# A change to a kernel

A Trainium2 kernel in raw Bass. Each change is traced through the code before it is run; then its result is given, and at the end why.

## The inputs

From the reference program:

~~~python
D_MODEL = 1024
BATCH = 1
SEQ = 512
DEPTH = 1
DEC_BATCH = 8
DEC_SEQ = 8
PAST_LEN = 4096
PAGE_SIZE = 128
EPS = 1e-6
D_FF = ((8 * D_MODEL // 3 + 127) // 128) * 128
GLA_WIDTH = D_MODEL // 2
GLA_HEADS = 4
GLA_DV = GLA_WIDTH // GLA_HEADS
GLA_DK = GLA_DV // 2
GLA_QK_WIDTH = GLA_HEADS * GLA_DK
GLA_GATE_RANK = 16
GLA_TAU = 16.0
GLA_CHUNK = 16
S5_WIDTH = D_MODEL - GLA_WIDTH
S5_P = 16
S5_GROUPS = S5_WIDTH // S5_P
S5_N = 64
S5_DT_MIN = 0.001
S5_DT_MAX = 0.1
MIX_WIDTH = GLA_WIDTH + S5_WIDTH
CROSS_HEADS = 4
CROSS_DH = D_MODEL // CROSS_HEADS
MEM_LEN = 256
IN_SIZES = (GLA_QK_WIDTH, GLA_QK_WIDTH, GLA_WIDTH, GLA_GATE_RANK, GLA_WIDTH, S5_WIDTH)
IN_WIDTH = sum(IN_SIZES)
SPLIT_POINTS = tuple(int(s) for s in np.cumsum(IN_SIZES)[:-1])
kernel_name = "hymba_gla_s5_macaron_decode_step"
~~~

The reference program's inputs, by name, type and shape:

~~~text
x_prompt: float32 [1, 512, 1024]
x_sample: float32 [8, 8, 1024]
state_gla: float32 [1, 8, 4, 64, 128]
state_s5_re: float32 [1, 8, 32, 64]
state_s5_im: float32 [1, 8, 32, 64]
cache_mem_k: float32 [1, 8, 256, 4, 256]
cache_mem_v: float32 [1, 8, 256, 4, 256]
mem_prompt: float32 [1, 256, 1024]
g_ffn1: float32 [1, 1024]
w_ffn1_gu: float32 [1, 1024, 5632]
w_ffn1_down: float32 [1, 2816, 1024]
g_mix: float32 [1, 1024]
w_in: float32 [1, 1024, 2064]
w_gla_gate: float32 [1, 16, 256]
b_gla_gate: float32 [1, 256]
g_gla_out: float32 [1, 128]
s5_lambda_re: float32 [1, 32, 64]
s5_lambda_im: float32 [1, 32, 64]
s5_log_dt: float32 [1, 32]
s5_b_re: float32 [1, 32, 64, 16]
s5_b_im: float32 [1, 32, 64, 16]
s5_c_re: float32 [1, 32, 16, 64]
s5_c_im: float32 [1, 32, 16, 64]
s5_d: float32 [1, 32, 16]
s5_w_glu: float32 [1, 32, 16, 16]
s5_b_glu: float32 [1, 32, 16]
w_out: float32 [1, 1024, 1024]
g_cross: float32 [1, 1024]
g_mem: float32 [1, 1024]
w_cq: float32 [1, 1024, 1024]
w_ckv: float32 [1, 1024, 2048]
w_co: float32 [1, 1024, 1024]
g_ffn2: float32 [1, 1024]
w_ffn2_gu: float32 [1, 1024, 5632]
w_ffn2_down: float32 [1, 2816, 1024]
g_final: float32 [1024]
~~~

## The kernel

This version passes the check below. Parts that the changes do not touch are left out, as marked.

~~~python
import math
from contextlib import ExitStack
import concourse.bass as bass
from concourse import mybir
F32 = mybir.dt.float32
F32R = mybir.dt.float32r
I32 = mybir.dt.int32
ALU = mybir.AluOpType
ACT = mybir.ActivationFunctionType
AX = mybir.AxisListType.X
P = 128
D = 1024
KD = D // P
TP, NB, BT = 512, 8, 8
TS = NB * BT
T = TP + TS
# ... lines 17 to 22 left out
H, DK, DV, RANK = 4, 64, 128, 16
TAU = 16.0
CH = 64
LEVELS = (1, 2, 4, 8, 16, 32)
NCH = TP // CH
G, N5, P5 = 32, 64, 16
# ... lines 29 to 39 left out
C_ID, C_SCAN, C_MASK, C_CHUNK, C_BATCH = 0, P, P + T, P + T + 7 * CH, P + T + 7 * CH + C5P
C_END = C_BATCH + NB
G_FFN1, G_MIX, G_CROSS, G_FFN2, G_FINAL, G_MEM = range(6)
def hymba_kernel(nc, A, O, consts):
    with ExitStack() as ctx:
# ... lines 45 to 50 left out
        def S(name):
            if name not in sems:
                sems[name] = ctx.enter_context(nc.semaphore(name))
            return sems[name]
        cst = sb("cst", [P, C_END])
        ident = cst[:, C_ID:C_ID + P]
# ... lines 57 to 61 left out
        gains = sb("gains", [P, 6, KD])
# ... lines 63 to 65 left out
        Xs = alias("Xs", 2 * KD * T)
        xh = sb("xh", [P, KD, T], F32R)
        xl = sb("xl", [P, KD, T], F32R)
        Hs = alias("Hs", 2 * KD * T)
        yh = sb("yh", [P, KD, T], F32R)
        yl = sb("yl", [P, KD, T], F32R)
        raw = sb("raw", [P, 2, KD * P])
        wh = sb("wh", [P, 2, KD * P], F32R)
        wl = sb("wl", [P, 2, KD * P], F32R)
# ... lines 75 to 78 left out
        gs, us, act = (gua[:, i, :] for i in range(3))
        mst = sb("mst", [P, 6])
        AR = sb("AR", [P, 16 * T + MW])
        PR = AR[:, 0:16 * T].rearrange("p (f t) -> p f t", t=T)
        MM = AR[:, 16 * T:16 * T + MW]
        def view(base, at, *dims):
# ... lines 85 to 87 left out
            v = base[:, at:at + n]
# ... lines 89 to 93 left out
        PS = ctx.enter_context(nc.psum_tensor("PS", [P, 8, 512], F32))
        def bank(b, *dims, at=0, rows=P):
            n = 1
            for d in dims:
                n *= d
            v = PS[0:rows, :, :].rearrange("p b n -> p (b n)")[:, b * 512 + at:b * 512 + at + n]
            if len(dims) == 1:
                return v
            names = "abcd"[:len(dims)]
            return v.rearrange(f"p ({' '.join(names)}) -> p {' '.join(names)}",
                               **{k: d for k, d in zip(names[1:], dims[1:])})
# ... lines 105 to 111 left out
        wgate = view(MM, 8896, H * DK)
        bgate = view(MM, 9152, 2)
        ggla = view(MM, 9154, 1)
        wzg = view(MM, 9168, KD, RANK)
# ... lines 116 to 124 left out
        sm = view(MM, 9296, 15, G)
        x0 = view(MM, 9776, NB, G)
        s1 = view(MM, 10032, NB, G)
        bglu = view(MM, 10288, 4)
        Win = view(Hs, 0, G, P)
        TT = view(Hs, 4096, G, P)
        bU, bV, BV, Bb = (view(AR, 512 * i, G, P5) for i in range(4))
# ... lines 132 to 135 left out
        dd = AR[0:P5, 4416:4416 + G]
# ... lines 137 to 140 left out
        nat = view(MM, 5120, 4, P)
        nat2 = view(MM, 5632, 4, P)
        x0n = view(MM, 6144, 2, P)
        x0sn = view(MM, 6400, 2, P)
# ... lines 145 to 165 left out
        KVN = view(MM, 4096, 2, 2 * D)
        mh = yh[:, :, 0:M]
        ml = yl[:, :, 0:M]
        mnat = view(MM, 4096, 2, D)
        msq = view(MM, 6144, D)
        qT = PR[:, 0:8, :]
        PT = view(AR, 8 * T, H, 2, TP)
        KB = [view(Xs, 4096, 2, D), view(Xs, 6144, 2, D), view(MM, 0, 2, D), view(MM, 2048, 2, D)]
        KBT = view(MM, 8192, KD, M)
        pp = view(Xs, 0, H, M)
        att = view(Xs, 1024, 16)
        os = view(Xs, 1040, 2, M)
        qz = view(Xs, 2048, KD, NB, 4 * BT)
        PTz = view(MM, 4096, 2, H, NB, 4 * BT)
# ... lines 180 to 185 stand in the diff
            groups.append(dict(kind=kind, src=src, n=nblk, K=K, row0=row0, cols=cols, n0=n0, **kw))
        def ffn(which):
            f0 = 0
            for i, nf in enumerate(FGROUPS):
                add("gu", A[f"w_ffn{which}_gu"], 2 * nf, KD, 0, (f0 * P, F + f0 * P, P), f0=f0 + (which - 1) * FT)
                add("down", A[f"w_ffn{which}_down"], KD, nf, f0 * P, (0, P, 2 * P),
# ... lines 192 to 194 left out
        add("proj", A["w_in"], 8, KD, 0, (0, P, 2 * P), f0=0, first=True)
        add("proj", A["w_in"], 8, KD, 0, (D + RANK, D + RANK + P, 2 * P), f0=8)
        add("down", A["w_out"], KD, KD, 0, (0, P, 2 * P), norm=2, half=False)
        add("kv", A["w_ckv"], 16, KD, 0, (0, P, 2 * P))
        add("q", A["w_cq"], KD, KD, 0, (0, P, 2 * P))
        add("down", A["w_co"], KD, KD, 0, (0, P, 2 * P), norm=3, half=False)
        ffn(2)
# ... lines 202 to 207 stand in the diff
        w_lo = S("w_lo")
        mm_done = S("mm_done")
        ps_free = S("ps_free")
# ... lines 211 to 224 left out
                self.n[name] = self.n.get(name, 0) + by
                self.eng.wait_ge(S(name), self.n[name])
        def chunk(t, k):
# ... lines 228 to 270 stand in the diff
                    for n in range(2 * NB):
                        if n < 2:
                            e.wait_ge(mm_done, groups[W_O]["n0"] + 2)
                        elif n < 4:
                            e.wait_ge(S("s_mm"), 4)
                        elif n < 4 + NB:
                            e.wait_ge(S("kbt_mm"), 2 * (n - 4) + 2)
# ... lines 278 to 284 stand in the diff
        def _(e):
            e.memset(mean_d[:], 1.0 / D).then_inc(s_const, 1)
# ... lines 287 to 290 left out
            def sums(m):
# ... lines 292 to 296 left out
                for k in range(KD):
# ... lines 298 to 302 left out
            TTT, TSC = e.tensor_tensor, e.tensor_scalar
# ... lines 304 to 312 left out
            def exp(o, x, k, pw):
# ... lines 314 to 316 left out
                for part in (LN2_HI, LN2_LO):
                    own(TSC(pw, k, -part, None, ALU.mult))
# ... lines 319 to 331 left out
                return t[:, :, j:j + 1].rearrange("p g a -> p (g a)")
            def wide(t, n):
# ... lines 334 to 340 stand in the diff
                mul(dr, dt, lr)
                mul(th, dt, li)
# ... lines 343 to 345 left out
                for part in (PI_A, PI_B, PI_C):
                    own(TSC(t0, t1, -part, None, ALU.mult))
# ... lines 348 to 370 left out
                mul(fr, fr, sm[:, 14, :])
# ... lines 372 to 374 left out
                mul(fi, fi, sm[:, 14, :])
                for w in (1, 2, 4):
                    times(pr[:, :, w + 1:2 * w + 1], pi[:, :, w + 1:2 * w + 1], pr[:, :, 1:w + 1], pi[:, :, 1:w + 1],
                          pr[:, :, w:w + 1].broadcast_to([P, G, w]), pi[:, :, w:w + 1].broadcast_to([P, G, w]),
# ... lines 379 to 381 left out
                own(TSC(bV[0:64], bV[0:64], -1.0, None, ALU.mult))
                tb = view(prep, 0, G, P5)
                mul(Bb, bU, wide(fr, P5))
                mul(tb, bV, wide(fi, P5))
                own(TTT(Bb, Bb, tb, ALU.add))
                mul(BV, bV, wide(fr, P5))
                mul(tb, bU, wide(fi, P5))
                own(TTT(BV, BV, tb, ALU.subtract))
                for out, U, V, p_r, p_i, n, name in ((WT, Bb, BV, prr, pir, L5, "wt_ok"), (CA, cU, cV, pr, pi, L5 + 1, "ca_ok")):
                    for g in range(0, G, 8):
                        gg = slice(g, g + 8)
                        tv = view(AR, 0, 8, n, P5)
                        def over_j(t):
                            return t[:, gg, None, :].broadcast_to([P, 8, n, P5])
                        def over_q(t):
                            return t[:, gg, :][:, :, :, None].broadcast_to([P, 8, n, P5])
# ... lines 398 to 403 left out
                mul(s1, x0, a8r[:, None, :].broadcast_to([P, NB, G]))
                mul(t8, x0s, a8i[:, None, :].broadcast_to([P, NB, G]))
# ... lines 406 to 428 left out
            sums(1)
            e.wait_ge(mm_done, groups[W_IN]["n0"] + 2)
# ... lines 431 to 436 stand in the diff
            mark(TSC(PR[:, 0:2, :], PR[:, 0:2, :], DK ** -0.5, None, ALU.mult), "q_ok")
            e.wait_ge(S("scan_ok"), 1)
# ... lines 439 to 445 left out
            for lv, hs in enumerate(LEVELS):
# ... lines 447 to 470 left out
        def _(e):
# ... lines 472 to 474 left out
            def dense(n, par, K, xa, xb, width=TH, parts=2, ready=None, first_k=0):
# ... lines 476 to 478 left out
                for i in range(K):
# ... lines 480 to 482 left out
                    for wi, (w, x) in enumerate(((wh, xa), (wh, xb), (wl, xa))):
# ... lines 484 to 488 left out
            def dense_group(gi, xa, xb, ready=None, after_first=None, **kw):
                g = groups[gi]
                first = 0
                if ready or after_first:
                    first = 1
# ... lines 494 to 497 left out
                with e.Fori(first, g["n"] // 2) as i:
# ... lines 499 to 501 left out
                mm(bank(b, 512), mean[:], src[:, 0:512])
                return mm(bank(b + 1, T - 512), mean[:], src[:, 512:T])
# ... lines 504 to 513 stand in the diff
                    w = min(P, T - j * P)
                    last = e.transpose(bank(4 + 2 * (k % 2), w, at=j * P), xin[0:w, j, k * P:(k + 1) * P],
                                       ident[0:w, 0:w])
                last.then_inc(S("x_tr"), 1)
            def s5_turn():
                e.wait_ge(S("d_s5"), 16 * 12)
                e.transpose(bank(4, G), nat2[0:G, 0, :], ident[0:G, 0:G])
                e.transpose(bank(4, G, at=G), nat2[0:G, 1, :], ident[0:G, 0:G]).then_inc(S("lam_mm"), 1)
                for j in range(4):
                    last = e.transpose(bank(5, P, at=j * P), nat[:, j, :], ident)
                last.then_inc(S("c_mm"), 1)
                e.wait_ge(S("x0n_in"), 64)
                for j in range(2):
                    e.transpose(bank(6, P, at=j * P), x0n[:, j, :], ident)
                    last = e.transpose(bank(6, P, at=256 + j * P), x0sn[:, j, :], ident)
                last.then_inc(S("x0_mm"), 1)
            def s5_matrices():
                e.wait_ge(S("wt_ok"), 1)
                for r in range(8):
                    if r >= 2:
                        e.wait_ge(S("win_ok"), r - 1)
                    for j in range(4):
                        last = e.transpose(bank(4 + r % 2, P, at=j * P), WT[:, 4 * r + j, :, :].rearrange("p s q -> p (s q)"), ident)
                    last.then_inc(S("win_mm"), 1)
                e.wait_ge(S("ca_ok"), 1)
                for r in range(8):
                    if r >= 2:
                        e.wait_ge(S("kt_ok"), r - 1)
                    for j in range(4):
                        g = 4 * r + j
                        last = mm(bank(6 + r % 2, P, at=j * P, rows=P5), Bb[:, g, :],
# ... lines 545 to 548 left out
            def ffn_pe(first, m):
                done = groups[first]["f0"]
                for i, nf in enumerate(FGROUPS):
                    if i == 0:
                        dense_group(first, xh, xl, ready=(x_lo, 8 * m), after_first=lambda: rms(m))
                    else:
                        dense_group(first + 2 * i, xh, xl)
                    if first == 0 and i == 0:
                        s5_turn()
                    dense_group(first + 2 * i + 1, yh, yl, ready=(hid_lo, done))
# ... lines 559 to 564 left out
            for k in range(KD):
                for j in range(2):
                    last = mm(bank(6 + j, TH, rows=RANK), wzg[:, k, :], h[:, k, j * TH:(j + 1) * TH],
                              start=k == 0, stop=k == KD - 1)
            last.then_inc(S("zg_mm"), 1)
            e.wait_ge(ps_free, groups[W_OUT]["n0"] + 2)
            for s in range(L5):
                if s >= 2:
                    e.wait_ge(S("ut_ok"), s - 1)
                for j in range(4):
                    last = e.transpose(bank(s % 2, P, at=j * P, rows=C5), PR[:, 12 + j, s::L5], ident)
                last.then_inc(S("ut_mm"), 1)
            e.wait_ge(S("ut_ok"), L5)
            for r in range(5):
                if r >= 2:
                    e.wait_ge(S("u2_ok"), r - 1)
                for j in range(7 * r, min(G, 7 * r + 7)):
                    last = e.transpose(bank(2 + r % 2, C5, at=(j % 7) * C5),
                                       UT[:, j, :, :].rearrange("p s q -> p (s q)"), ident[0:C5, 0:C5])
# ... lines 584 to 587 left out
            e.wait_ge(S("d_gla"), 16 * 3)
            for i in range(2):
                for j in range(2):
                    last = mm(bank(2 * i + j, TH), wgate[0:RANK, i * P:(i + 1) * P], zg[0:RANK, j * TH:(j + 1) * TH])
            last.then_inc(S("z_mm"), 1)
            for r in range(5):
                if r >= 2:
                    e.wait_ge(S("d_ok"), r - 1)
                for j in range(7 * r, min(G, 7 * r + 7)):
                    at = (j % 7) * C5
                    mm(bank(4 + 2 * (r % 2), C5, at=at), Win[:, j, :], u2[:, j, :])
                    mm(PS[0:64, 5 + 2 * (r % 2), at:at + C5], Win[:, j, 64:128], u2[:, j, :])
                    last = mm(PS[64:128, 5 + 2 * (r % 2), at:at + C5], Win[:, j, 0:64], u2[:, j, :])
# ... lines 601 to 603 left out
            for r in range(8):
                if r == 4:
                    e.wait_ge(S("d_ok"), 5)
                for j in range(4):
                    g = 4 * r + j
                    mm(bank(r, P, at=j * P, rows=C5), u2[:, g, :], TT[:, g, :], start=j == 0, stop=False, skip_group_check=True)
            e.wait_ge(S("xs_ends"), 2)
            for r in range(8):
                e.wait_ge(S("xs_ok"), r // 4 + 1)
                for j in range(4):
                    g = 4 * r + j
                    last = mm(bank(r, P, at=j * P, rows=C5), XS[:, g, :], CA[:, g, 1:, :].rearrange("p j q -> p (j q)"),
# ... lines 616 to 619 left out
            e.transpose(bank(2, P), s1[:, 0:4, :].rearrange("p b g -> p (b g)"), ident)
            e.transpose(bank(2, P, at=P), s1[:, 4:8, :].rearrange("p b g -> p (b g)"), ident)
            e.transpose(bank(2, P, at=2 * P, rows=G), sm[:, 14, :], ident).then_inc(S("s1_mm"), 1)
# ... lines 623 to 631 left out
            e.wait_ge(S("glu_in"), 16 * 9)
# ... lines 633 to 645 left out
            for r in range(len(LEVELS) + 1):
# ... lines 647 to 663 left out
                if r == 0:
                    e.wait_ge(S("ke_ok"), 1)
                    e.wait_ge(S("vtok_ok"), NT)
                    for j in range(NT):
# ... lines 668 to 670 left out
                        for f in range(2):
                            last = e.transpose(bank(6 + j % 2, P, at=f * P, rows=w), gk[0][:, f, j * P:j * P + w], ident)
# ... lines 673 to 696 left out
            for f in range(2):
                for hh in range(2):
                    hd, a = 2 * f + hh, hh * DK
                    B = 4 * f + 2 * hh
                    for c in range(1, NCH):
                        mm(bank(B, CH, at=c * CH), Sall[a:a + DK, f, c, :], gq[1][a:a + DK, f, c * CH:(c + 1) * CH],
                           start=(c == 1), stop=False, skip_group_check=True)
                    for b in range(NB):
                        t0 = TP + b * BT
                        mm(bank(B, BT, at=t0), S0[a:a + DK, f, b, :], gq[1][a:a + DK, f, t0:t0 + BT],
                           start=(b == 0), stop=False, skip_group_check=True)
                    for j in range(NT):
                        w = min(P, T - j * P)
                        last = mm(bank(B, w, at=j * P), vtok[:, j, hd * DV:(hd + 1) * DV], SC[:, hd, j, 0:w],
# ... lines 711 to 720 left out
            for k in range(KD):
                if k >= 2:
                    e.wait_ge(S("memx_lo"), k - 1)
                for j in range(2):
                    last = e.transpose(bank(4 + k % 2, P, at=j * P), mnat[:, j, k * P:(k + 1) * P], ident)
# ... lines 726 to 728 left out
            for r in range(8):
                if r >= 2:
                    e.wait_ge(S("nat_ok"), r - 1)
                for j in range(4):
                    last = e.transpose(bank(4 + r % 2, P, at=j * P), KVT[:, 4 * (r % 4) + j, (r // 4) * P:(r // 4 + 1) * P], ident)
# ... lines 734 to 737 left out
            def prompt_scores(j):
                for hd in range(H):
                    for f in range(2):
                        last = mm(bank(4 * (1 - j % 2), M, at=hd * M), qT[:, 2 * hd + f, j * P:(j + 1) * P],
# ... lines 742 to 744 left out
            for j in range(4):
# ... lines 746 to 752 left out
                for hd in range(H):
                    for f in range(2):
                        last = e.transpose(bank(6, P, at=(2 * hd + f) * P), pp[:, hd, f * P:(f + 1) * P], ident)
                last.then_inc(S("pt_mm"), 1)
            e.wait_ge(S("pt_ok"), 4)
            for f in range(8):
                if f >= 2:
                    e.wait_ge(S("pv_lo"), f - 1)
                for j in range(2):
                    last = mm(bank(4 + f % 2, TP), KVN[:, j, D + f * P:D + (f + 1) * P], PT[:, f // 2, j, :],
                              start=j == 0, stop=j == 1)
                last.then_inc(S("pv_mm"), 1)
            def turn_keys(b, half):
                if b:
                    e.wait_ge(S(("kbt_a", "kbt_v")[half]), b)
                for f in range(4 * half, 4 * half + 4):
                    for j in range(2):
                        last = e.transpose(bank(0, P, at=f * M + j * P), KB[b % 4][:, j, f * P:(f + 1) * P], ident)
                last.then_inc(S("kbt_mm"), 1)
            def turn_probs(c):
                e.wait_ge(S("p_ok"), 5 + c)
                for j in range(2):
# ... lines 775 to 781 stand in the diff
            for b in range(NB):
                for half in range(2):
                    e.wait_ge(S(("kbt_a", "kbt_v")[half]), b + 1)
# ... lines 785 to 787 left out
                                      KBT[:, 2 * hd + f, :], start=(b % 4 == 0 and f == 0), stop=(b % 4 == 3 and f == 1),
                                      skip_group_check=True)
# ... lines 790 to 796 stand in the diff
            for c in range(2):
                if c:
# ... lines 799 to 805 stand in the diff
                                      KB[b % 4][:, j, hd * CD:(hd + 1) * CD], start=(b % 4 == 0 and j == 0),
                                      stop=(b % 4 == 3 and j == 1), skip_group_check=True)
                    last.then_inc(S("pvs_mm"), 1)
            for c in range(2):
                e.wait_ge(S("os_ok"), c + 1)
                for f in range(2):
                    last = e.transpose(bank(2 + c, P, at=f * P), os[:, c, f * P:(f + 1) * P], ident)
# ... lines 813 to 817 left out
            for j in range(NT):
# ... lines 819 to 821 left out
                for k in range(KD):
                    e.wait_ge(S("yy_ok"), k + 1)
                    last = e.transpose(bank(2 * (j % 2), P, at=k * P, rows=w), yy[:, k, j * P:j * P + w], ident)
                last.then_inc(S("y_tr"), 1)
        @block.scalar
        def _(e):
            mark = Mark(e)
            def conv(gi, i, par):
                n0, K = groups[gi]["n0"], groups[gi]["K"]
                e.wait_ge(raw_in[par], i * 16 + (n0 // 2 * 16 + 16))
                e.wait_ge(mm_done, i * 2 + (n0 + par + 1))
                e.activation(wh[:, par, 0:K * P], raw[:, par, 0:K * P], ACT.Copy).then_inc(w_hi, 1)
            def group(gi, body, hook=None):
                g = groups[gi]
                def step(i, last, hook=None):
                    conv(gi, i, 1)
# ... lines 838 to 840 left out
                    if not last:
                        conv(gi, i + 1, 0)
                    elif gi + 1 < len(groups):
                        conv(gi + 1, 0, 0)
# ... lines 845 to 850 left out
            def norm_in(m, i, par):
                e.wait_ge(acc_ready, i * 2 + (8 * m + par - 1))
                k = i * 2 + par
                if m < 4:
                    e.activation(chunk(xh, k), chunk(h, k), ACT.Copy,
                                 scale=gains[:, gain_of[m], bass.ds(k, 1)]).then_inc(x_hi, 1)
# ... lines 857 to 860 left out
            def ffn(gi, m):
                for i in range(len(FGROUPS)):
                    g, d = groups[gi + 2 * i], groups[gi + 2 * i + 1]
                    def hidden(i, n, par, g=g):
# ... lines 865 to 867 left out
                        else:
                            e.wait_ge(hid, i + (g["f0"] + 1))
                            e.activation(chunk(yh, i), us[:], ACT.Copy).then_inc(hid_hi, 1)
# ... lines 871 to 873 left out
                            norm_in(d["norm"], i, par)
                    group(gi + 2 * i, hidden, hook=(lambda: rms(m)) if i == 0 else None)
# ... lines 876 to 887 stand in the diff
                e.activation(xh[:, k, :], h[:, k, :], ACT.Copy, scale=gains[:, G_FFN1, k:k + 1]).then_inc(x_hi, 1)
# ... lines 889 to 894 stand in the diff
                e.activation(Win[:, 4 * r:4 * r + 4, :], bank(4 + r % 2, 4, P), ACT.Copy).then_inc(S("win_ok"), 1)
            group(W_IN, nothing, hook=lambda: rms(1))
# ... lines 897 to 901 left out
            with nc.allow_non_contiguous_dma(reason="16 columns a row"):
                e.wait_ge(S("tt_zero"), 2)
                for gi in range(8):
                    e.dma_start(wglu[16 * gi:16 * gi + 16, :, 16 * gi:16 * gi + 16],
                                A["s5_w_glu"][0].rearrange("(j g) p q -> g p j q", j=4)[gi]).then_inc(S("glu_in"), 16)
            for s in range(L5):
                e.wait_ge(S("ut_mm"), s + 1)
                e.activation(UT[:, :, s, :], bank(s % 2, G, P5, rows=C5), ACT.Copy).then_inc(S("ut_ok"), 1)
# ... lines 910 to 919 left out
            for r in range(8):
                e.wait_ge(S("y_mm"), r + 1)
                for t in range(2):
                    e.activation(Y2[:, 4 * t:4 * t + 4, 64 * r:64 * r + 64].rearrange("p t (g q) -> p g t q", g=4),
                                 bank(r, 4, L5, P5, rows=C5)[:, :, 4 * t:4 * t + 4, :], ACT.Gelu_apprx_tanh).then_inc(S("y_g"), 1)
            for f in range(4):
# ... lines 926 to 928 left out
                e.activation(sig.rearrange("p (a t) -> p a t", a=2), PS[:, 2 * (f % 2):2 * (f % 2) + 2, 0:TH], ACT.Sigmoid,
                             bias=bglu[:, f:f + 1]).then_inc(S("sig_ok"), 1)
# ... lines 931 to 933 left out
            for a, nm in enumerate(("re", "im")):
                for j in range(2):
                    e.dma_start(O[f"s5_{nm}_s"][0].rearrange("(j b) g n -> j (b g) n", j=2)[j],
                                s1o[:, j, 64 * a:64 * a + 64]).then_inc(s5_out, 16)
                e.dma_start(O[f"s5_{nm}_p"][0, 0], s1o[0:G, 2, 64 * a:64 * a + 64]).then_inc(s5_out, 16)
            e.wait_ge(S("zt_mm"), L5)
            for f in range(2):
                e.dma_start(S0[:, f, :, :], A["state_gla"][0, :, 2 * f:2 * f + 2].rearrange("b q d e -> (q d) b e")).then_inc(S("s0_in"), 16)
            for j in range(NT):
                w = min(P, T - j * P)
                e.wait_ge(S("vtok_mm"), j + 1)
                e.activation(vtok[0:w, j, :], bank(6 + j % 2, 512, rows=w), ACT.Copy).then_inc(S("vtok_ok"), 1)
            e.wait_ge(S("ke_rel"), 2)
            e.activation(ge[0], ge[0], ACT.Exp, scale=1.0 / TAU).then_inc(S("ke_exp"), 1)
            for j in range(NT):
                w = min(P, T - j * P)
                e.wait_ge(S("ktok_mm"), j + 1)
                e.activation(ktok[0:w, j, :], bank(6 + j % 2, 2 * P, rows=w), ACT.Copy).then_inc(S("ktok_ok"), 1)
            for lv, hs in enumerate(LEVELS):
# ... lines 953 to 971 left out
            for hd in range(H):
                e.wait_ge(S("og_ok"), hd + 1)
                e.activation(yh[:, hd, :], us[:] if hd % 2 else act[:], ACT.Copy).then_inc(S("mix_hi"), 1)
# ... lines 975 to 981 left out
            e.dma_start(mnat, A["mem_prompt"][0].rearrange("(j p) d -> p j d", p=P)).then_inc(S("mem_in"), 16)
            def norm2(i, n, par):
# ... lines 984 to 990 stand in the diff
            group(W_OUT, norm2, hook=memory_squares)
            e.wait_ge(mm_done, groups[KV]["n0"] + 2)
            for k in range(KD):
                e.wait_ge(S("memt_mm"), k + 1)
                e.activation(mh[:, k, :], bank(4 + k % 2, M), ACT.Copy, scale=gains[:, G_MEM, k:k + 1]).then_inc(S("memx_hi"), 1)
            group(KV, nothing)
            e.wait_ge(S("nat_ok"), 8)
            for j in range(2):
                for a, nm in enumerate(("mem_k", "mem_v")):
                    e.dma_start(O[nm][0, 0, j * P:(j + 1) * P].rearrange("m h d -> m (h d)"),
                                KVN[:, j, a * D:(a + 1) * D]).then_inc(kv_out, 16)
            group(W_Q, nothing, hook=lambda: rms(2))
            def softmax(r, w):
# ... lines 1004 to 1006 left out
                for hd in range(H):
                    e.activation(pp[0:w, hd, :], bank(4 * (1 - r % 2), H, M, rows=w)[:, hd, :], ACT.Exp, bias=att[0:w, 4 + hd:5 + hd],
# ... lines 1009 to 1046 left out
        def _(e):
            mark = Mark(e)
            TTT, TSC, STT, CP = e.tensor_tensor, e.tensor_scalar, e.scalar_tensor_tensor, e.tensor_copy
            def own(ins):
                mark(ins, "dve_own")
            def conv(gi, i, par):
                n0, K = groups[gi]["n0"], groups[gi]["K"]
                e.wait_ge(w_hi, i * 2 + (n0 + par + 1))
                TTT(wl[:, par, 0:K * P], raw[:, par, 0:K * P], wh[:, par, 0:K * P].bitcast(F32), ALU.subtract).then_inc(w_lo, 1)
            def group(gi, body, hook=None):
                g = groups[gi]
                def step(i, last, hook=None):
                    conv(gi, i, 1)
# ... lines 1060 to 1063 left out
                    if not last:
                        conv(gi, i + 1, 0)
                    elif gi + 1 < len(groups):
                        conv(gi + 1, 0, 0)
# ... lines 1068 to 1078 left out
            def norm_in(m, i, par):
                k = i * 2 + par
                if m < 4:
                    e.wait_ge(x_hi, i * 2 + (8 * m + par + 1))
                    STT(chunk(xl, k), chunk(h, k), gains[:, gain_of[m], bass.ds(k, 1)], chunk(xh, k).bitcast(F32),
# ... lines 1084 to 1103 left out
            def ffn(gi, m):
                for i in range(len(FGROUPS)):
                    g = groups[gi + 2 * i]
                    def hidden(i, n, par, g=g):
# ... lines 1108 to 1111 left out
                        else:
                            TTT(two(us[:]), halves(2), two(R[:]), ALU.mult).then_inc(ps_free, 1)
                            e.wait_ge(ps_free, n + 3)
                            e.wait_ge(g_act, i + (g["f0"] + 1))
                            TTT(us[:], us[:], act[:], ALU.mult).then_inc(hid, 1)
                            e.wait_ge(hid, i + (g["f0"] + 1))
                            e.wait_ge(hid_hi, i + (g["f0"] + 1))
                            TTT(chunk(yl, i), us[:], chunk(yh, i).bitcast(F32), ALU.subtract).then_inc(hid_lo, 1)
                    group(gi + 2 * i, hidden, hook=(lambda: rms(m)) if i == 0 else None)
                    if gi == 0 and i == 0:
# ... lines 1122 to 1128 stand in the diff
                mark(e.reciprocal(sm[:, 14, :], sm[:, 14, :]), "prep_in")
                e.wait_ge(S("c_mm"), 1)
                cc = bank(5, G, P5)
                mark(CP(cU[0:64], cc[0:64]), "prep_in")
                mark(TSC(cU[64:128], cc[64:128], -1.0, None, ALU.mult), "prep_in")
                mark(TSC(cV[0:64], cc[64:128], -1.0, None, ALU.mult), "prep_in")
                mark(TSC(cV[64:128], cc[0:64], -1.0, None, ALU.mult), "prep_in")
                e.wait_ge(S("x0_mm"), 1)
                mark(CP(x0, bank(6, NB, G)), "prep_in")
                mark(CP(x0s, bank(6, NB, G, at=256)), "prep_in")
# ... lines 1139 to 1155 stand in the diff
                e.wait_ge(S("kt_mm"), r + 1)
                mark(CP(Kt[:, 4 * r:4 * r + 4, :], bank(6 + r % 2, 4, P, rows=P5)), "kt_ok")
# ... lines 1158 to 1164 stand in the diff
                    f = i * 2 + (f0 + par)
                    TTT(two(chunk(PR, f)), halves(2 * par), two(R[:]), ALU.mult).then_inc(ps_free, 1)
                return body
# ... lines 1168 to 1173 stand in the diff
            def one_col(t, j):
                return t[:, :, j:j + 1].rearrange("p g a -> p (g a)")
            for r in range(5):
                n = min(G, 7 * r + 7) - 7 * r
                e.wait_ge(S("u2_mm"), r + 1)
                mark(CP(u2[:, 7 * r:7 * r + n, :], bank(2 + r % 2, n, C5)), "u2_ok")
            e.wait_ge(S("z_mm"), 1)
            for i in range(2):
                mark(TSC(two(zb[:, i, :]), halves(2 * i), bgate[:, i:i + 1], None, ALU.add), "z_sb")
# ... lines 1183 to 1200 left out
            for half in range(2):
                gg = slice(16 * half, 16 * half + 16)
                own(CP(zin[64:128, gg], zz[0:64, gg]))
# ... lines 1204 to 1207 left out
            own(TTT(sm[:, 14, :], one_col(zz, C5P - 1), one_col(zin, C5P - 1), ALU.subtract))
            e.sem_inc(S("s1_ok"), 1)
            e.wait_ge(S("s1_mm"), 1)
            own(CP(s1o[:, 0:2, :], bank(2, 2, P)))
            mark(CP(s1o[0:G, 2, :], bank(2, P, at=2 * P, rows=G)), "s1o_ok")
            for j in range(L5):
                e.wait_ge(S("zt_mm"), j + 1)
                mark(CP(zT[:, :, j::L5], bank(4 + j % 2, 4, C5)), "zt_ok")
# ... lines 1216 to 1221 left out
            def against(dst, t0, t1, size, at):
                n = (t1 - t0) // size
                bb = zb[:, :, t0:t1].rearrange("p a (n s) -> p a n s", s=size)
                return TTT(dst[:, :, t0:t1].rearrange("p a (n s) -> p a n s", s=size),
                           bb[:, :, :, at:at + 1].broadcast_to([P, 2, n, size]), bb, ALU.subtract)
# ... lines 1227 to 1237 left out
            def take(r):
                b = 4 * (r % 2)
                e.wait_ge(S("lev_mm"), r + 1)
                own(e.copy_predicated(SCp, level_mask[:, r, :][:, None, None, :].broadcast_to([P, H, 4, CH]),
                                      PS[:, b:b + 4, 0:256].rearrange("p h (j t) -> p h j t", j=4)))
                if r <= 3:
                    own(e.copy_predicated(SCs[0:TS], level_mask[0:TS, r, :][:, None, :].broadcast_to([TS, H, CH]),
# ... lines 1245 to 1247 left out
            for lv, hs in enumerate(LEVELS):
# ... lines 1249 to 1258 left out
            for a in range(2):
                own(CP(SC[a * CH:(a + 1) * CH, :, 0:4, a * CH:(a + 1) * CH], SCp[a * CH:(a + 1) * CH]))
            mark(CP(SC[0:TS, :, 4, 0:CH], SCs[0:TS]), "sc_ok")
# ... lines 1262 to 1313 left out
            def kv(i, n, par):
                CP(chunk(KVT, i * 2 + par), bank(2 * par, M)).then_inc(ps_free, 1)
# ... lines 1316 to 1401 left out
def kernel(**inputs):
# ... lines 1403 to 1407 left out
    arrays, A, O = {}, {}, {}
    for name in _INS:
        a = _np.ascontiguousarray(inputs[name])
        arrays[f"in_{name}"] = a
        A[name] = nc.dram_tensor(f"in_{name}", a.shape, _mybir.dt.from_np(a.dtype), kind="ExternalInput").ap()
    c = constants()
    arrays["in_constants"] = c
    consts = nc.dram_tensor("in_constants", c.shape, _mybir.dt.float32, kind="ExternalInput").ap()
    for name, shape in _OUTS:
        O[name] = nc.dram_tensor(f"out_{name}", shape, _mybir.dt.float32, kind="ExternalOutput").ap()
# ... lines 1418 to 1420 left out
~~~

## The check

Each version is built for the chip and then run in the instruction-level simulator with its race detector on. The run must end, and the outputs must be finite and agree with the reference within bounds. A version can fail by a data race, a semaphore race, a deadlock, NaN or inf, wrong values, a read of memory that it has not written, or a refusal by the build. The simulator fills memory that was never written with NaN and refuses most reads of bytes that still belong to an earlier tile. The race detector takes semaphore waits and drains, with what follows from them, as order. Queue order serves between TensorE's matmuls and transposes, except in the row-tile case below; on another engine it does not order a compute instruction's write after an earlier compute instruction's read, whatever the distance. It also counts as data races, when nothing orders them, two engines on one PSUM bank and 32-partition quadrant, reads included; two matmuls from different row tiles of one tiling mode into one bank and quadrant; and two Pool instructions in which different Q7 cores both read or both write the same 16 partitions, the cores being counted from each operand's start partition. A wait on an engine's compute instruction covers its earlier compute instructions. Most reads of SBUF or PSUM bytes last written under another tensor's name are refused, padding included.

## Change 1, to the kernel above

~~~diff
--- before.py
+++ after.py
@@ -180,6 +180,7 @@
         yy = PR[:, 0:8, :]
         yo = view(MM, 0, 2, D)
         xin = view(MM, 0, NT, D)
+        gnat = us[0:6 * KD, 0:P]
         groups = []
         def add(kind, src, nblk, K, row0, cols, **kw):
             n0 = sum(g["n"] for g in groups)
@@ -202,6 +203,7 @@
         W_IN, W_OUT, KV, W_Q, W_O, FFN2 = 6, 8, 9, 10, 11, 12
         gain_of = {0: G_FFN1, 1: G_MIX, 2: G_CROSS, 3: G_FFN2, 4: G_FINAL}
         s_load, s_const = S("s_load"), S("s_const")
+        kb_in = [S(f"kb_in{i}") for i in range(4)]
         s_x, x_ev = S("s_x"), S("x_ev")
         raw_in = [S("raw_in0"), S("raw_in1")]
         w_hi = S("w_hi")
@@ -228,43 +230,58 @@
             return t[:, bass.ds(k, 1), :].rearrange("p a t -> p (a t)")
         @block.sync
         def _(e):
-            e.dma_start(xin[:, 0:4, :], A["x_prompt"][0].rearrange("(n p) d -> p n d", p=P)).then_inc(s_x, 16)
+            def load_x(k):
+                e.dma_start(xin[:, 0:4, k * P:(k + 2) * P],
+                            A["x_prompt"][0, :, k * P:(k + 2) * P].rearrange("(n p) d -> p n d", p=P)).then_inc(kb_in[k // 2], 16)
+            def parameters(i):
+                with nc.allow_non_contiguous_dma(reason="16-column rows of w_in, small parameters"):
+                    if i == 1:
+                        for a in range(2):
+                            e.dma_start(nat2[0:G, 0, a * 64:(a + 1) * 64], A["s5_lambda_re"][0]).then_inc(S("d_s5"), 16)
+                            e.dma_start(nat2[0:G, 1, a * 64:(a + 1) * 64], A["s5_lambda_im"][0]).then_inc(S("d_s5"), 16)
+                        e.dma_start(sm[:, 0, :], A["s5_log_dt"].broadcast_to([P, G])).then_inc(S("d_s5"), 16)
+                    if 2 <= i <= 3:
+                        a = i - 2
+                        part = A[("s5_b_re", "s5_b_im")[a]][0].rearrange("g n p -> n g p")
+                        e.dma_start(bU[64 * a:64 * a + 64], part).then_inc(S("d_s5"), 16)
+                        e.dma_start(bV[64 * (1 - a):64 * (1 - a) + 64], part).then_inc(S("d_s5"), 16)
+                        e.dma_start(nat[:, :, 64 * a:64 * a + 64],
+                                    A[("s5_c_re", "s5_c_im")[a]][0].rearrange("(j g) p n -> (g p) j n", j=4)).then_inc(S("d_s5"), 16)
+                    if i == 4:
+                        e.dma_start(dd, A["s5_d"][0].rearrange("g p -> p g")).then_inc(S("d_s5"), 16)
+                        for a, nm in enumerate(("state_s5_re", "state_s5_im")):
+                            part = A[nm][0].rearrange("(j b) g n -> (b g) j n", j=2)
+                            e.dma_start(x0n[:, :, 64 * a:64 * a + 64], part).then_inc(S("x0n_in"), 16)
+                            e.dma_start(x0sn[:, :, 64 * (1 - a):64 * (1 - a) + 64], part).then_inc(S("x0n_in"), 16)
+                    if i == 5:
+                        e.dma_start(wzg, A["w_in"][0, :, D:D + RANK].rearrange("(k p) r -> p k r", p=P)).then_inc(S("wzg_in"), 16)
+                        e.dma_start(wgate[0:RANK, :], A["w_gla_gate"][0]).then_inc(S("d_gla"), 16)
+                        e.dma_start(bgate, A["b_gla_gate"][0].rearrange("(f p) -> p f", p=P)).then_inc(S("d_gla"), 16)
+                        e.dma_start(ggla, A["g_gla_out"][0].rearrange("(p a) -> p a", a=1)).then_inc(S("d_gla"), 16)
+                        e.dma_start(bglu, A["s5_b_glu"][0].rearrange("(j g) p -> (g p) j", j=4)).then_inc(S("glu_in"), 16)
+            e.dma_start(ident, consts[:, C_ID:C_ID + P]).then_inc(S("mem_in"), 16)
             e.dma_start(xin[0:TS, 4, :], A["x_sample"].rearrange("b t d -> (b t) d")).then_inc(s_x, 16)
-            e.dma_start(cst[:], consts).then_inc(S("cst_in"), 16)
+            load_x(0)
             for g in groups:
                 K, (c0, c1, step) = g["K"], g["cols"]
                 src = g["src"][0, g["row0"]:g["row0"] + K * P, :].rearrange("(k p) n -> p k n", p=P)
-                def load(i):
-                    for par in range(2):
+                def load(i, pars=(0, 1)):
+                    for par in pars:
                         e.wait_ge(w_lo, i * 2 + (g["n0"] + par + 1))
                         e.dma_start(raw[:, par, 0:K * P].rearrange("p (k n) -> p k n", k=K),
                                     src[:, :, bass.ds(i * step + (c0, c1)[par], P)]).then_inc(raw_in[par], 16)
                 first = 0
                 if g is groups[0]:
-                    first = 1
-                    load(0)
-                    e.wait_ge(S("x_tr"), KD)
-                    with nc.allow_non_contiguous_dma(reason="16-column rows of w_in, small parameters"):
-                        e.dma_start(wzg, A["w_in"][0, :, D:D + RANK].rearrange("(k p) r -> p k r", p=P)).then_inc(S("wzg_in"), 16)
-                        e.dma_start(wgate[0:RANK, :], A["w_gla_gate"][0]).then_inc(S("d_gla"), 16)
-                        e.dma_start(bgate, A["b_gla_gate"][0].rearrange("(f p) -> p f", p=P)).then_inc(S("d_gla"), 16)
-                        e.dma_start(ggla, A["g_gla_out"][0].rearrange("(p a) -> p a", a=1)).then_inc(S("d_gla"), 16)
-                        for a in range(2):
-                            e.dma_start(nat2[0:G, 0, a * 64:(a + 1) * 64], A["s5_lambda_re"][0]).then_inc(S("d_s5"), 16)
-                            e.dma_start(nat2[0:G, 1, a * 64:(a + 1) * 64], A["s5_lambda_im"][0]).then_inc(S("d_s5"), 16)
-                        e.dma_start(sm[:, 0, :], A["s5_log_dt"].broadcast_to([P, G])).then_inc(S("d_s5"), 16)
-                        for a, nm in enumerate(("s5_b_re", "s5_b_im")):
-                            part = A[nm][0].rearrange("g n p -> n g p")
-                            e.dma_start(bU[64 * a:64 * a + 64], part).then_inc(S("d_s5"), 16)
-                            e.dma_start(bV[64 * (1 - a):64 * (1 - a) + 64], part).then_inc(S("d_s5"), 16)
-                            e.dma_start(nat[:, :, 64 * a:64 * a + 64],
-                                        A[("s5_c_re", "s5_c_im")[a]][0].rearrange("(j g) p n -> (g p) j n", j=4)).then_inc(S("d_s5"), 16)
-                        e.dma_start(dd, A["s5_d"][0].rearrange("g p -> p g")).then_inc(S("d_s5"), 16)
-                        for a, nm in enumerate(("state_s5_re", "state_s5_im")):
-                            part = A[nm][0].rearrange("(j b) g n -> (b g) j n", j=2)
-                            e.dma_start(x0n[:, :, 64 * a:64 * a + 64], part).then_inc(S("x0n_in"), 16)
-                            e.dma_start(x0sn[:, :, 64 * (1 - a):64 * (1 - a) + 64], part).then_inc(S("x0n_in"), 16)
-                        e.dma_start(bglu, A["s5_b_glu"][0].rearrange("(j g) p -> (g p) j", j=4)).then_inc(S("glu_in"), 16)
+                    first = 6
+                    load(0, (0,))
+                    load_x(2)
+                    load(0, (1,))
+                    load_x(4)
+                    load_x(6)
+                    e.dma_start(cst[:, C_SCAN:C_END], consts[:, C_SCAN:C_END]).then_inc(S("cst_in"), 16)
+                    for i in range(1, first):
+                        load(i)
+                        parameters(i)
                 if g is groups[W_O]:
                     first = 1
                     load(0)
@@ -278,7 +295,7 @@
                         else:
                             e.wait_ge(S("pvs_mm"), n - 4 - NB + 1)
                         kv_src = A["cache_mem_k" if n < NB else "cache_mem_v"][0, n % NB]
-                        e.dma_start(KB[n % 4], kv_src.rearrange("(j p) h d -> p j (h d)", p=P)).then_inc(S(f"kb_in{n % 4}"), 16)
+                        e.dma_start(KB[n % 4], kv_src.rearrange("(j p) h d -> p j (h d)", p=P)).then_inc(kb_in[n % 4], 16)
                 with e.Fori(first, g["n"] // 2) as i:
                     load(i)
         @block.gpsimd
@@ -334,7 +351,7 @@
                 return t[:, :, None].broadcast_to([P, G, n])
             def s5_parameters():
                 dt, dr, th, mag, r8, sn, cs, lr, li, t0, t1, t2, fr, fi = (sm[:, i, :] for i in range(14))
-                e.wait_ge(S("prep_in"), 8)
+                e.wait_ge(S("prep_in"), 9)
                 e.wait_ge(S("d_s5"), 16 * 12)
                 exp(t0, dt, t1, t2)
                 own(e.tensor_copy(dt, t0))
@@ -431,6 +448,7 @@
             e.memset(TT, 0.0).then_inc(S("tt_zero"), 1)
             e.wait_ge(mm_done, groups[W_OUT]["n0"] + 2)
             e.memset(wglu, 0.0).then_inc(S("tt_zero"), 1)
+            e.wait_ge(S("cst_in"), 16)
             mark(TTT(keep5, sm[:, 4, :][:, :, None].broadcast_to([P, G, C5P]),
                 chunk_keep[:, None, :].broadcast_to([P, G, C5P]), ALU.mult), "keep_ok")
             e.wait_ge(ps_free, groups[W_OUT]["n0"] + 2)
@@ -504,10 +522,13 @@
             def rms(m):
                 e.wait_ge(acc_ready, 8 * (m + 1))
                 mean_squares(acc, mean_d, 4).then_inc(ss, 1)
-            e.wait_ge(S("cst_in"), 16)
+            e.wait_ge(S("mem_in"), 16)
             e.wait_ge(s_const, 5)
-            e.wait_ge(s_x, 32)
+            e.wait_ge(s_load, 6 * 16)
+            e.transpose(bank(3, 6 * KD), gnat, ident[0:6 * KD, 0:6 * KD]).then_inc(S("lam_mm"), 1)
+            e.wait_ge(s_x, 16)
             for k in range(KD):
+                e.wait_ge(kb_in[k // 2], 16)
                 if k >= 2:
                     e.wait_ge(x_ev, k - 1)
                 for j in range(NT):
@@ -775,7 +796,7 @@
                     last = e.transpose(bank(4 + c, P, at=j * P), pp[:, c, j * P:(j + 1) * P], ident)
                 last.then_inc(S("pt_mm"), 1)
             e.wait_ge(S("pv_lo"), 8)
-            e.wait_ge(S("kb_in0"), 16)
+            e.wait_ge(kb_in[0], 32)
             turn_keys(0, 0)
             turn_keys(0, 1)
             e.wait_ge(S("qz_ok"), 4)
@@ -790,7 +811,7 @@
                     last.then_inc(S("ssm_mm"), 1)
                     if b + 1 < NB:
                         if half == 0:
-                            e.wait_ge(S(f"kb_in{(b + 1) % 4}"), 16 * ((b + 1) // 4 + 1))
+                            e.wait_ge(kb_in[(b + 1) % 4], 16 * ((b + 1) // 4 + 2))
                         turn_keys(b + 1, half)
                     elif half == 0:
                         turn_probs(0)
@@ -799,7 +820,7 @@
                     turn_probs(1)
                 e.wait_ge(S("pt_ok"), 5 + c)
                 for b in range(4 * c, 4 * c + 4):
-                    e.wait_ge(S(f"kb_in{b % 4}"), 16 * (b // 4 + 3))
+                    e.wait_ge(kb_in[b % 4], 16 * (b // 4 + 4))
                     for hd in range(H):
                         for j in range(2):
                             last = mm(PS[32 * hd:32 * hd + 32, c, 0:CD], PTz[:, j, hd, b, :],
@@ -876,12 +897,10 @@
                     group(gi + 2 * i + 1, down)
             def nothing(i, n, par):
                 pass
-            with nc.allow_non_contiguous_dma(reason="gains, 4 KB each"):
-                for i, name in enumerate(("g_ffn1", "g_mix", "g_cross", "g_ffn2", "g_final", "g_mem")):
-                    g = A[name] if name == "g_final" else A[name][0]
-                    e.dma_start(gains[:, i, :], g.rearrange("(k p) -> p k", p=P)).then_inc(s_load, 16)
-            conv(0, 0, 0)
-            e.wait_ge(s_load, 6 * 16)
+            for i, name in enumerate(("g_ffn1", "g_mix", "g_cross", "g_ffn2", "g_final", "g_mem")):
+                g = A[name] if name == "g_final" else A[name][0]
+                e.dma_start(gnat[KD * i:KD * i + KD, :], g.rearrange("(k p) -> k p", p=P)).then_inc(s_load, 16)
+            e.wait_ge(S("prep_in"), 1)
             e.wait_ge(s_const, 5)
             for k in range(KD):
                 e.wait_ge(x_ev, k + 1)
@@ -889,6 +908,8 @@
                 if k >= 2:
                     e.wait_ge(acc_ready, k - 1)
                 e.activation(sq[:, k % 2, :], h[:, k, :], ACT.Square).then_inc(sq_ready, 1)
+                if k == 0:
+                    conv(0, 0, 0)
             ffn(0, 0)
             for r in range(8):
                 e.wait_ge(S("win_mm"), r + 1)
@@ -984,7 +1005,7 @@
                 e.wait_ge(ps_free, n + 3)
                 norm_in(2, i, par)
             def memory_squares():
-                e.wait_ge(S("mem_in"), 16)
+                e.wait_ge(S("mem_in"), 32)
                 for j in range(2):
                     mark(e.activation(msq, mnat[:, j, :], ACT.Square, accum_out=mst[:, j:j + 1]), "act_own")
                 e.activation(mst[:, 2:4], mst[:, 0:2], ACT.Sqrt, bias=eps[:], scale=1.0 / D).then_inc(S("mrt"), 1)
@@ -1122,7 +1143,7 @@
                         s5_turned()
                     group(gi + 2 * i + 1, down(groups[gi + 2 * i + 1]))
             def s5_turned():
-                e.wait_ge(S("lam_mm"), 1)
+                e.wait_ge(S("lam_mm"), 2)
                 mark(CP(sm[:, 7:9, :], bank(4, 2, G)), "prep_in")
                 own(TTT(sm[:, 12:14, :], sm[:, 7:9, :], sm[:, 7:9, :], ALU.mult))
                 own(TTT(sm[:, 14, :], sm[:, 12, :], sm[:, 13, :], ALU.add))
@@ -1139,17 +1160,18 @@
             e.sem_inc(w_lo, 2)
             e.sem_inc(mm_done, 2)
             e.sem_inc(ps_free, 2)
-            conv(0, 0, 0)
+            e.wait_ge(S("lam_mm"), 1)
+            mark(CP(gains[:].rearrange("p i k -> p (i k)"), bank(3, 6 * KD)), "prep_in")
             def x_low(k):
                 e.wait_ge(x_hi, k + 1)
                 STT(xl[:, k, :], h[:, k, :], gains[:, G_FFN1, k:k + 1], xh[:, k, :].bitcast(F32), ALU.mult, ALU.subtract).then_inc(x_lo, 1)
             for k in range(KD):
                 e.wait_ge(S("x_tr"), k + 1)
                 mark(CP(h[:, k, :], bank(4 + 2 * (k % 2), T)), "x_ev")
-                if k == 0:
-                    e.wait_ge(s_load, 6 * 16)
-                else:
+                if k:
                     x_low(k - 1)
+                if k == 1:
+                    conv(0, 0, 0)
             x_low(KD - 1)
             ffn(0, 0)
             for r in range(8):
@@ -1158,7 +1180,6 @@
             own(TTT(ktmp, ident[0:P5, None, 0:P5].broadcast_to([P5, G, P5]), dd[:, :, None].broadcast_to([P5, G, P5]), ALU.mult))
             mark(TTT(Kt[:, :, 0:P5], Kt[:, :, 0:P5], ktmp, ALU.add), "ktd_ok")
             e.wait_ge(S("wzg_in"), 16)
-            e.wait_ge(s_load, 6 * 16)
             mark(TTT(wzg, wzg, gains[:, G_MIX, :][:, :, None].broadcast_to([P, KD, RANK]), ALU.mult), "wzg_ok")
             def proj(f0, scales):
                 def body(i, n, par):
@@ -1168,6 +1189,7 @@
             group(W_IN, proj(0, True), hook=lambda: rms(1))
             e.wait_ge(S("tt_in"), 16 * L5)
             group(W_IN + 1, proj(8, False))
+            e.wait_ge(S("cst_in"), 16)
             e.wait_ge(S("zg_mm"), 1)
             mark(TTT(two(zg[0:RANK, :]), PS[0:RANK, 6:8, 0:TH], two(R[0:RANK, :]), ALU.mult), "zg_ok")
             e.wait_ge(S("tables_ok"), 1)
~~~

### Trace

1. Hunks in order.
 - `gnat = us[0:6 * KD, 0:P]`: a 48 x 128 view of `us`.
 - `kb_in`: the list of `kb_in0..3`.
 - SP: `load_x` in four column pieces on `kb_in`, `ident` alone on `mem_in`, the rest of `cst` on `cst_in`, parameters spread over trips 1 to 5 of group 0, `first = 6`.
 - KB loads use the list.
 - Pool: `prep_in` 9, and a new `cst_in` wait before `keep5`.
 - PE: waits on `mem_in`, `s_load`, `s_x` 16 and `kb_in`; a gains transpose into bank 3 raising `lam_mm`; KB waits raised by 16.
 - ACT: gain DMAs go to `gnat`; a wait on `prep_in` 1; `conv(0, 0, 0)` moved into k = 0; `mem_in` 32.
 - DVE: `lam_mm` 2; copy of bank 3 to `gains`; `conv` moved to k = 1; two `s_load` waits removed; a `cst_in` wait added.

2. Gains path. Are all 48 rows written before PE reads them? Six DMAs write `gnat[KD * i:KD * i + KD, :]`, rows 0-7 up to 40-47, each [8, 128], with +16 on `s_load`. PE waits `6 * 16` and `mem_in` 16, which covers `ident`. The input is [48, 128], the identity [48, 48], the output `bank(3, 48)` on 128 partitions. It is an fp32 SBUF-to-PSUM transpose, legal for TensorE. Output column 8i+k at partition p is g_i[128k+p], and `gains` is flattened as `p (i k)`, so the values land where the old rearranged DMA put them.

3. Who reads `gains`, and when? DVE waits `lam_mm` 1, copies PSUM to SBUF and marks `prep_in`; `Mark` itself waits for the count. ACT waits `prep_in` 1 before its first `scale=gains[...]`. DVE's `x_low` and `wzg` multiply follow that mark, so the removed `s_load` waits are replaced. `us` is next written by DVE in `hidden`, after the `lam_mm` wait, so the write follows the PE read.

4. Bank 3 is also a dense-group bank (`halves(2 * par)` reads banks 2 and 3 for par 1), and `e.sem_inc(ps_free, 2)` frees it before the copy. Could the first dense write race with the DVE read? The first dense work has `ready=(x_lo, 8 * m)` and needs wl block 0, whose `w_lo` increment comes from `conv(0, 0, 0)` on DVE at k = 1. The gains copy is earlier on DVE and its completion is waited through `mark`. Bank 3 is therefore read out first. The x transposes use banks 4-7, another place. The Trainium skill's PSUM page makes bank and quadrant the unit of collision; none meets here.

5. `lam_mm` counts 1 from the gains transpose and 2 from `s5_turn`, both PE increments in program order. DVE waits 1, then 2. `prep_in`: gains 1, lambda copy 1, reciprocal 1, cU/cV 4, x0 and x0s 2, total 9. Pool waits 9. Both agree.

6. Start-up cycle of waits. SP: `ident`, the sample rows, `load_x(0)`; then `load(0, (0,))` waits `w_lo` >= 1, met by DVE's `sem_inc(w_lo, 2)`, which precedes DVE's `lam_mm` wait; par 1 needs 2, met too. PE k = 0 waits `kb_in[0]` 16. DVE copies h0 (`x_ev` 1). ACT writes xh0, squares, then `conv(0, 0, 0)` on `raw_in[0]` 16 and `mm_done` 1, which DVE preset to 2. DVE k = 1: `x_tr` 2, copy, `x_low(0)` on `x_hi` 1, then conv on `w_hi` 1. All of these are supplied. At k = 2 PE needs `x_ev` 1; at k = 7, `x_ev` 6 and `kb_in[3]` 16. `load_x(6)` depends on nothing later. No cycle closes.

7. x pieces: k = 0, 2, 4, 6 write columns 0-255, 256-511, 512-767 and 768-1023 on `kb_in[0..3]`. PE's `k // 2` picks the matching one. Tile row 4 comes under `s_x` 16. Every transposed byte is covered.

8. Parameter trips. Does `first = 6` exceed the trips of group 0? `FGROUPS` is left out. D_FF is 2816, so 22 blocks; `W_IN` = 6 means three subgroups, and the down weight has K = nf in a buffer of KD = 8 blocks, so the first holds at least 22 - 16 = 6. Trips 0 to 5 exist, and `Fori(6, nf)` takes the rest.
 `load(1)` waits `w_lo` 3 and 4; `load(5)` waits 11 and 12, that is blocks 8 and 9 converted out of at least 12, all within the group that PE runs before `s5_turn`. So the parameters are issued in time.
 Counts: `d_s5` 5 + 3 + 3 + 1 = 12, `x0n_in` 4, `d_gla` 3, `glu_in` 1 + 8 = 9. All match the waits.

9. The wait `x_tr` KD that guarded the parameters is gone. Could they now run into xin? `w_lo` 4 is block 1, converted by DVE inside `ffn(0, 0)`, after its loop has waited `x_tr` 8. Besides, xin is MM 0-5119, `nat` starts at 5120 and `bgate` and the others in MM lie above it. `bU`, `bV` and `dd` lie in AR, and parameters arrive later than before. No overlap.

10. KB counts after one extra 16 per slot: K b=0 needs 32; b=1, `16 * (0 + 2)` = 32; b=4, 48; b=7, 48. V b=0 is load n = 8 in slot 0: x, K0, K4, V0 = 64 = `16 * 4`; V b=4, 80. Each slot's next load still waits for the previous tile's `kbt_mm` or `pvs_mm`, so increments of two KB loads do not mix, and the x increment was consumed long before.

11. `mem_in`: 16 from `ident`, 16 from `mnat`. PE's early wait can only be met by `ident`, since ACT issues `mnat` far later, after PE's work. `memory_squares` waits 32. Does another reader of `mnat` wait 16? The PE lines before its `mnat` transposes are left out. Every printed `mem_in` wait is updated, so nothing printed faults.

12. `cst` split. `ident` on DVE (`ktmp`) follows `lam_mm`, hence PE's `mem_in` wait. The chunk and mask columns: Pool waits `cst_in` before `chunk_keep`, and DVE before `zg`, ahead of `level_mask` in `take`. No printed reader precedes these waits. The DMA of C_SCAN:C_END depends on nothing late.

13. Forecast: no printed line gives a fault. The riskiest new access is the bank 3 copy beside the freed dense banks, closed by `conv(0, 0, 0)` now following the copy on DVE. The remaining doubt is an unprinted waiter on `mem_in` or an unprinted early reader of `cst`. A pass is expected.

Verdict before the run: it passes the check (chance of passing: 83 in 100).

### Result

The version passed the check. It also gave the right result on a Trainium2 chip.

## Why change 1 passed

A near version failed with a data race:

~~~text
PsumBankConflict: PSUM bank conflict (core 0): DVE READ(PS) and the earlier PE WRITE(PS) both use PSUM bank 7, partitions 0-31, and nothing orders them: the earlier instruction is PE instruction #11 and engine DVE is only synchronized with PE instructions through #1.
Prior Instruction I-1449 :  PE Matmult out=[dt.float32@PS_set+3584:[[4096, 128], [1, 64]]] in=[dt.float32@cst_set:[[1224, 64], [1, 64]], dt.float32@AR_set+13440:[[19968, 64], [1, 128]]] start_tensor_calc=True stop_tensor_calc=True is_transpose=True tile_size=(64, 128) tile_position=(0, 0)  update:S[x_tr]++1
[cut]
~~~

From that version to this one:

~~~diff
--- before.py
+++ after.py
@@ -526,5 +526,5 @@
             e.wait_ge(s_const, 5)
             e.wait_ge(s_load, 6 * 16)
-            e.transpose(bank(7, 6 * KD, at=256), gnat, ident[0:6 * KD, 0:6 * KD]).then_inc(S("lam_mm"), 1)
+            e.transpose(bank(3, 6 * KD), gnat, ident[0:6 * KD, 0:6 * KD]).then_inc(S("lam_mm"), 1)
             e.wait_ge(s_x, 16)
             for k in range(KD):
@@ -1162,5 +1162,5 @@
             e.sem_inc(ps_free, 2)
             e.wait_ge(S("lam_mm"), 1)
-            mark(CP(gains[:].rearrange("p i k -> p (i k)"), bank(7, 6 * KD, at=256)), "prep_in")
+            mark(CP(gains[:].rearrange("p i k -> p (i k)"), bank(3, 6 * KD)), "prep_in")
             def x_low(k):
                 e.wait_ge(x_hi, k + 1)
~~~

The easiest place to break was the new PSUM use at start-up: PE transposes `gnat` into PSUM, and DVE copies it out while PE already runs the x transposes, which write `bank(4 + 2 * (k % 2), w, at=j * P)`. T is 576, so each k fills one bank and 64 columns of the next: banks 4 and 5, or 6 and 7.

The passing code uses `bank(3, 6 * KD)`, outside 4 to 7. The first later writers of bank 3 are dense matmuls, which need `w_lo` from DVE's `conv(0, 0, 0)` and `x_lo`; both come after `mark(CP(gains[:]...` on DVE.

The near version put the gains at `bank(7, 6 * KD, at=256)`. The message's PE write is a 64-row transpose at PSUM offset 3584 (bank 7, column 0) with `S[x_tr]++1`: the sample tail of an odd k, likely k = 1. For k below 2 PE waits for no `x_ev`, so nothing orders that write after DVE's read, DVE being synchronized only through PE #1. The columns (0 to 63 against 256 to 303) are disjoint, but the rule, in the PSUM skill page and the message, is by bank and 32-partition quadrant.

The trace in hindsight. The forecast was right. Step 4 decided it: it set the gains read in bank 3 against the x transposes in "banks 4-7" and the dense writes held behind `conv(0, 0, 0)`. That is the place where the near version failed.



Step 8's order of trips leaned on `FGROUPS`, and steps 11 and 12 on left-out lines: a further `mem_in` waiter before the `mnat` transposes, and an early reader of the split `cst`. The pass settles these in the simulator, and the chip gave the right result in the run reported.

To carry over. When a start-up transpose is given a spare PSUM place, list every bank that the neighbouring TensorE writes reach, spill into the next bank included, and check what orders them after the other engine's read; disjoint columns of one bank do not help.
